# A change to a kernel

A Trainium2 kernel in Tile. Each change is traced through the code before it is run; then its result is given, and at the end why.

## The inputs

From the reference program:

~~~python
D_MODEL = 1024
BATCH = 1
SEQ = 1024
DEPTH = 1
DEC_BATCH = 8
DEC_SEQ = 8
PAST_LEN = 2048
PAGE_SIZE = 128
FOX_HEADS = 8
FOX_HEAD_DIM = 64
GLA_HEADS = 4
GLA_KEY_DIM = 64
GLA_VAL_DIM = 128
GLA_GATE_RANK = 16
GLA_GATE_TAU = 16.0
GLA_CHUNK = 64
Q_BLOCK = 128
FFN_DIM = 2752
NORM_EPS = 1e-6
PROJ_SIZES = (
    FOX_HEADS * FOX_HEAD_DIM,
    FOX_HEADS * FOX_HEAD_DIM,
    FOX_HEADS * FOX_HEAD_DIM,
    FOX_HEADS,
    GLA_HEADS * GLA_KEY_DIM,
    GLA_HEADS * GLA_KEY_DIM,
    GLA_HEADS * GLA_VAL_DIM,
    GLA_HEADS * GLA_VAL_DIM,
    GLA_GATE_RANK,
)
PROJ_WIDTH = sum(PROJ_SIZES)
MIX_WIDTH = FOX_HEADS * FOX_HEAD_DIM + GLA_HEADS * GLA_VAL_DIM
kernel_name = 'fox_gla_parallel_heads_macaron_step'
~~~

The reference program's inputs, by name, type and shape:

~~~text
x_prompt: float32 [1, 1024, 1024]
x_sample: float32 [8, 8, 1024]
cache_k: float32 [1, 160, 128, 8, 64]
cache_v: float32 [1, 160, 128, 8, 64]
cache_logf: float32 [1, 160, 128, 8]
state_gla: float32 [1, 8, 4, 64, 128]
page_table: int32 [8, 16]
ffn1_norm_pre: float32 [1, 1024]
ffn1_w_gu: float32 [1, 1024, 5504]
ffn1_w_down: float32 [1, 2752, 1024]
ffn1_norm_post: float32 [1, 1024]
mix_norm_pre: float32 [1, 1024]
w_in: float32 [1, 1024, 3096]
b_forget: float32 [1, 8]
w_gate_up: float32 [1, 16, 256]
b_gate: float32 [1, 256]
gla_norm: float32 [1, 128]
w_out: float32 [1, 1024, 1024]
mix_norm_post: float32 [1, 1024]
ffn2_norm_pre: float32 [1, 1024]
ffn2_w_gu: float32 [1, 1024, 5504]
ffn2_w_down: float32 [1, 2752, 1024]
ffn2_norm_post: float32 [1, 1024]
~~~

## The kernel

This version passes the check below. Parts that the changes do not touch are left out, as marked.

~~~python
from contextlib import ExitStack
import numpy as np
import concourse.bass as bass
import concourse.tile as tile
from concourse import mybir
from concourse.masks import make_identity
F32 = mybir.dt.float32
F32R = mybir.dt.float32r
I32 = mybir.dt.int32
U8 = mybir.dt.uint8
AF = mybir.ActivationFunctionType
ALU = mybir.AluOpType
AX = mybir.AxisListType
PSUM = bass.MemoryType.PSUM
DRAM = bass.MemoryType.DRAM
P = 128
D = 1024
KB = 8
TP = 1024
TS = 64
T = TP + TS
# ... lines 22 to 27 stand in the diff
GROUPS1 = [[0, 1, 2, 3], [4, 5, 6, 7], [8, 9, 10, 11], [12, 13, 14, 15], [16, 17, 18, 19], [20, 21]]
EPS = 1e-6
NW = 3
NRAWW = 2
NSUMS = 3
NCW = 320
NMM = 3
# ... lines 35 to 42 left out
def run(g):
    for _ in g:
        pass
def together(*gens):
    live = list(gens)
    while live:
# ... lines 49 to 53 left out
class Sums:
    def __init__(self, gate, up, f, first=None):
        self.gate, self.up, self.f = gate, up, f
        self.i = 0 if first is None else first.count
        self.first = first or self
        self.first.count = self.i + 1
    def load(self, s):
        if self.first is self:
            nc = s.nc
            h = KB * P // 2
            lo, hi = slice(0, h), slice(h, 2 * h)
# ... lines 65 to 79 left out
class Feed:
    def __init__(self, step, reqs):
        self.step, self.reqs = step, reqs
        self.raws, self.parts = [], []
        self.taken = self.freed = 0
        self.ahead = NW
    def _raw(self):
# ... lines 87 to 92 left out
        pieces, _ = req
# ... lines 94 to 99 left out
    def _split(self):
# ... lines 101 to 107 left out
        if place is None:
            hi = s.W.tile([P, KB * P], F32R, name=s.uid("wh"), tag="whi", bufs=NW)
            lo = s.W.tile([P, KB * P], F32R, name=s.uid("wl"), tag="wlo", bufs=NW)
        else:
            hi, lo = place()
        s.split(hi[:, :n], lo[:, :n], t[:, :n])
        self.parts.append((hi, lo))
    def pump(self, ahead=None):
        ahead = ahead or self.ahead
        while len(self.parts) < min(len(self.reqs), self.freed + ahead):
            self._split()
        while len(self.raws) < min(len(self.reqs), len(self.parts) + NRAWW):
            self._raw()
        while len(self.raws) < min(len(self.reqs), len(self.parts) + NSUMS) and isinstance(self.reqs[len(self.raws)], Sums):
            self._raw()
    def get(self):
        while len(self.parts) <= self.taken:
            self._split()
        self.taken += 1
        return self.parts[self.taken - 1]
# ... lines 128 to 130 left out
class Part:
    def __init__(self, **kw):
        self.__dict__.update(kw)
    room = rb = end = None
    raw = early = False
    between = {}
class Step:
    def __init__(self, ctx, tc, A, O):
        self.ctx, self.tc, self.nc, self.A, self.O = ctx, tc, tc.nc, A, O
        nc = self.nc
        self.const = ctx.enter_context(tc.tile_pool(name="const", bufs=1))
        self.dram = ctx.enter_context(tc.tile_pool(name="dram", bufs=1, space=DRAM))
        self.n = 0
        self.side, self.quick, self.bg, self.pend = [], [], [], []
        self.ncw, self.ssb, self.xb = NCW, 3, 2
        self.ready = set()
        self.kept, self.later = False, []
# ... lines 148 to 153 stand in the diff
        self.ident = cp.tile([P, P], F32, name="ident")
        make_identity(nc, self.ident)
        self.ones = cp.tile([P, P], F32, name="ones")
        nc.vector.memset(self.ones, 1.0)
        self.mhalf = cp.tile([P, 4], F32, name="mhalf")
        nc.vector.memset(self.mhalf, -0.5)
        self.gain = cp.tile([P, 6, KB], F32, name="gain")
    def uid(self, s):
        self.n += 1
        return f"{s}_{self.n}"
    def split(self, hi, lo, src, noted=False):
        note = self.note if noted else lambda ins: ins
        for ins in (self.nc.scalar.copy(hi, src), self.nc.vector.tensor_tensor(out=lo, in0=src, in1=hi.bitcast(F32), op=ALU.subtract)):
            self.keep(ins)
            note(ins)
    def keep(self, ins):
        if self.kept:
            self.tc.keep_in_program_order(ins)
            self.note(ins)
# ... lines 173 to 178 stand in the diff
        pend, self.pend = self.pend, []
        for fn in pend:
            fn()
    def tick(self, us):
        self.flush()
        self.now += us
        self.step_side()
        self.due += us * self.rate
        while self.due >= 1:
            self.due -= 1
            self.piece()
    def step_side(self, force=False):
        for q in list(self.quick) + self.side[:1]:
            if force or self.now >= q[1]:
                with ExitStack() as st:
                    for ins in self.last.values() if self.pin else ():
                        st.enter_context(self.tc.issue_after(ins))
                    d = next(q[0], self)
                if d is self:
                    (self.quick if q in self.quick else self.side).remove(q)
                else:
                    q[1] = self.now + (d or STEP)
    def beside(self, g, quick=False, begin=False):
        d = next(g, self) if begin else 0.0
        if d is not self:
            (self.quick if quick else self.side).append([g, self.now + (d or 0.0)])
# ... lines 205 to 207 left out
    def in_calm(self):
        while self.kept and not self.calm:
            yield 1.0
    def drain(self, quick=False):
        self.flush()
        while self.quick or (self.side and not quick):
            self.step_side(True)
    def at(self, c0):
        if self.plain:
            return (*self.plain, c0)
        return (*self.ua, c0) if c0 < HALF else (*self.ub, c0 - HALF)
    def mm(self, n):
        return self.pm.tile([P, 512], F32, name=self.uid("mm"), tag="mm", bufs=self.nmm)[:, :n]
    def bank(self, i, n):
        if i < self.nmm:
            return self.mm(n)
        return self.other(n)
    def other(self, n):
        return self.px.tile([P, 512], F32, name=self.uid("mx"), tag="mx", bufs=3)[:, :n]
    def gemm(self, w, c0, n, packed=False):
        nc = self.nc
        hi, lo = w
        xh, xl, o = self.at(c0)
        ps = self.mm(n)
        for k in range(KB):
            s = slice(k * P, k * P + P)
            ops = [(ps, hi[:, s], xh), (ps, hi[:, s], xl), (ps, lo[:, s], xh)]
            if packed:
# ... lines 236 to 242 stand in the diff
        nc = self.nc
        if k < 2:
            sums.append(pool.tile([P, self.ncw], F32, name=self.uid("ss"), tag=f"ss{k}", bufs=self.ssb))
        sq = sums[k] if k < 2 else pool.tile([P, self.ncw], F32, name=self.uid("sq"), tag="sq", bufs=2)
        nc.scalar.activation(out=sq[:, :n], in_=yk, func=AF.Square)
        if k >= 2:
            odd = k % 2 and k < KB - 1
            s = sums[odd][:, :n]
            (nc.gpsimd if odd else nc.vector).tensor_tensor(out=s, in0=s, in1=sq[:, :n], op=ALU.add)
        if k == KB - 2:
            nc.vector.tensor_tensor(out=sums[0][:, :n], in0=sums[0][:, :n], in1=sums[1][:, :n], op=ALU.add)
    def ptile(self, kind):
        tag, bufs = self.banks[kind]
        return self.ps.tile([P, 512], F32, name=self.uid("n" + kind), tag=tag, bufs=bufs)
    def rms(self, sums, n, pool, kind):
        nc = self.nc
        wn = windows(n)
        col = self.ptile(kind)[:, :8]
        for j, o in enumerate(wn):
            nc.tensor.matmul(col[:, 2 * j:2 * j + 2], sums[0][:, o:o + P], self.ones[:, :2], start=True, stop=True)
        return self.rms_col(col, len(wn), pool)
    def rms_col(self, col, m, pool):
# ... lines 265 to 267 left out
        nc.vector.tensor_scalar(vs, col.rearrange("p (j c) -> p j c", c=2)[:, :m, 0], 1.0 / D, EPS, op0=ALU.mult, op1=ALU.add)
        self.pow = nc.gpsimd.tensor_tensor(out=vs, in0=vs, in1=self.mhalf[:, :m], op=ALU.pow).ins
        return vs
    def stat(self, sums, n, pool, out):
        yield self.haste or DREDUCE
        out.append(self.rms(sums, n, pool, "col"))
    def rms_diag(self, vs, pool):
        m = vs.shape[-1]
        dg = pool.tile([P, (self.ncw + P - 1) // P, P], F32, name=self.uid("dg"), tag="dg", bufs=1)
        self.nc.vector.tensor_tensor(out=dg[:, :m], in0=self.ident.unsqueeze(1).to_broadcast([P, m, P]), in1=vs.unsqueeze(2).to_broadcast([P, m, P]), op=ALU.mult)
        return dg
    def rms_rows(self, dg, n):
        rb = self.ptile("rows")
        for j, o in enumerate(windows(n)):
            self.nc.tensor.matmul(rb[:, o:o + P], self.ones, dg[:, j], start=True, stop=True)
        return rb
    def need(self, key):
        while key not in self.ready:
            self.step_side(True)
    def norm(self, y, y0, c0, n, pool, post=None, pre=None, v=None, key=None):
        nc = self.nc
        rows = lambda k: y[:, k, c0 - y0:c0 - y0 + n]
        if v is None:
            sums = []
            for k in range(KB):
                self.square(rows(k), k, n, pool, sums)
            v = [self.rms(sums, n, pool, "col2")]
        if post:
            gi, res, out = post
            xs = []
            def fetch():
                k = 2 * len(xs)
                if k < KB:
                    xs.append(pool.tile([P, 2, self.ncw], F32, name=self.uid("x"), tag="x", bufs=self.xb))
                    nc.sync.dma_start(xs[-1][:, :, :n], res[:, k:k + 2, c0:c0 + n])
            for _ in range(self.xb):
                fetch()
        while not v:
            yield
        yield self.haste / 3 or 2.0
        dg = self.rms_diag(v[0], pool)
# ... lines 309 to 314 stand in the diff
                    yield
                nc.vector.scalar_tensor_tensor(out=rows(k), in0=rows(k), scalar=self.gain[:, gi, k:k + 1], in1=rb[:, :n], op0=ALU.mult, op1=ALU.mult)
                (nc.gpsimd if k % 2 else nc.vector).tensor_tensor(out=rows(k), in0=rows(k), in1=xs[k // 2][:, k % 2, :n], op=ALU.add)
                if k % 2:
                    fetch()
                if k % 4 == 3:
                    s = slice(k - 3, k + 1)
                    nc.sync.dma_start(out[:, s, c0:c0 + n], y[:, s, c0 - y0:c0 - y0 + n])
                if pre is not None:
                    self.square(rows(k), k, n, pool, sums)
            if pre is None:
                self.ready.add((key, c0))
                return
            yield DREDUCE
            v = self.rms(sums, n, pool, "col2")
            yield 1.0
            dg = self.rms_diag(v, pool)
            yield DROWS
        rb = self.rms_rows(dg, n)
        xh, xl, o = self.at(c0)
        for k in range(KB):
            if k and k % 2 == 0:
                yield
            yk = rows(k)
            nc.vector.scalar_tensor_tensor(out=yk, in0=yk, scalar=self.gain[:, pre, k:k + 1], in1=rb[:, :n], op0=ALU.mult, op1=ALU.mult)
            uh, ul = xh[:, k, o:o + n], xl[:, k, o:o + n]
# ... lines 341 to 346 stand in the diff
        tile = lambda: pool.tile([P, 2, self.ncw], F32, name=self.uid("x"), tag="x", bufs=self.xb)[:, :, :n]
        while not self.kept:
            yield 5.0
        self.pin = True
        yield 10.0 if c0 == 0 else 1.0
        sums = []
        for k in range(0, KB, 2):
# ... lines 354 to 357 left out
            for j in range(2):
                self.square(t[:, j], k + j, n, pool, sums)
# ... lines 360 to 362 left out
        v = self.rms(sums, n, pool, "col2")
        yield 3.0
        dg = self.rms_diag(v, pool)
        yield 3.0
        rb = self.rms_rows(dg, n)
        for k in range(0, KB, 2):
            t, x = tile(), tile()
            nc.sync.dma_start(t, raw[:, k:k + 2, c0:c0 + n])
            nc.sync.dma_start(x, res[:, k:k + 2, c0:c0 + n])
            yield 5.0
            yield from self.in_calm()
            for j in range(2):
                nc.vector.scalar_tensor_tensor(out=t[:, j], in0=t[:, j], scalar=self.gain[:, gi, k + j:k + j + 1], in1=rb[:, :n], op0=ALU.mult, op1=ALU.mult)
# ... lines 376 to 378 left out
    def ffn(self, w_gu, w_dn, f):
        nc = self.nc
        hid, sgs, sums = {}, {}, {}
# ... lines 382 to 386 left out
        def gated(t, src, x):
            if f.tanh:
                self.note(nc.scalar.activation(out=t, in_=src, func=AF.Tanh, scale=0.5))
# ... lines 390 to 396 left out
        def rooted(out, src, rb, eng=nc.vector):
            self.note(eng.tensor_tensor(out=out, in0=src, in1=rb, op=ALU.mult))
        def rows(o):
            return None if f.rb is None else f.rb[:, o]
        def release(c0, n, fn):
            held = [] if f.rb is None else [f.hold[c] for c in f.hold if c0 <= c < c0 + n and f.hold[c] is not None]
            held[-1].append(fn) if held else self.soon(fn)
        def sg(hb):
            sgs[hb] = f.H.tile([P, f.n], F32, name=self.uid("sg"), tag="sg", bufs=2)
        def gate(hb, w, c0, n):
            o = slice(c0 - f.b0, c0 - f.b0 + n)
            ps = self.gemm(w, c0, n)
            t, rb = sgs[hb][:, o], rows(o)
            def evac():
                if rb is not None:
                    rooted(t, ps, rb)
                gated(t, ps if rb is None else t, ps)
            release(c0, n, evac)
        def up(hb, w, c0, n):
            o = slice(c0 - f.b0, c0 - f.b0 + n)
            ps = self.gemm(w, c0, n)
            hh, hl = hid[hb]
            t, rb = sgs[hb][:, o], rows(o)
# ... lines 420 to 426 stand in the diff
            o = slice(c0 - f.b0, c0 - f.b0 + n)
            ps = self.gemm(w, c0, n)
            hh, hl = hid[HB_TAIL]
            t, rb = sgs[HB_TAIL][:, o], rows(o)
            def evac():
                x = None
                if f.tanh:
                    x = f.H.tile([P, NCW], F32, name=self.uid("gx"), tag="gx", bufs=1)[64:, :n]
                    nc.scalar.copy(x, ps[:64])
                if rb is not None:
                    rooted(t[64:], ps[:64], rb[:64])
                gated(t[64:], ps[:64] if rb is None else t[64:], x)
                times(t[:64], t[64:], ps[64:])
                if rb is not None:
                    rooted(t[:64], t[:64], rb[:64])
                nc.scalar.copy(hh[:64, o], t[:64])
                nc.scalar.copy(hh[64:, o], t[:64])
                nc.vector.tensor_tensor(out=hl[:64, o], in0=t[:64], in1=hh[:64, o].bitcast(F32), op=ALU.subtract)
                nc.gpsimd.tensor_copy(hl[64:, o], self.zero[64:, :1].to_broadcast([64, n]))
            release(c0, n, evac)
        def down(g, d2, w, wt, c0, n, first, s0=0, sums=None):
            downs(g, [(d2, w, wt, c0, n, s0, sums)], first)
        def downs(g, parts, first):
            pds = {}
            last = g[-1:] if len(g) > 1 else g
            for hbs in ((g[:-1], last) if len(g) > 1 else (g,)):
                for part in parts:
                    d2, w, wt, c0, n, s0, sums = part
                    hi, lo = w
                    o = slice(c0 - f.b0, c0 - f.b0 + n)
                    seq = []
                    for e in range(2):
                        for hb in hbs:
                            i = g.index(hb)
                            hh, hl = hid[hb]
                            s = slice(s0 + (2 * i + e) * P, s0 + (2 * i + e) * P + P)
                            x, xl = hh[:, o], hl[:, o]
                            if hb == HB_TAIL:
                                ops = [(wt[:, e * P:e * P + P], x), (hi[:, s], xl)]
                            else:
                                ops = [(hi[:, s], x), (hi[:, s], xl), (lo[:, s], x)]
                            seq.append(((d2, c0, e), i, ops))
                    for key, i, ops in seq:
# ... lines 470 to 476 stand in the diff
        def evac_down(pds, first, d2, w, wt, c0, n, s0, sums):
            if first and f.room:
                self.need(("sevens", f.b0))
            for e in range(2):
                k = 2 * d2 + e
                yk = f.y[:, k, c0 - f.y0:c0 - f.y0 + n]
                if first:
                    self.note(nc.scalar.copy(yk, pds[d2, c0, e]))
                else:
                    self.note(nc.vector.tensor_tensor(out=yk, in0=yk, in1=pds[d2, c0, e], op=ALU.add))
                if sums is not None and not f.raw:
                    self.square(yk, k, n, f.N, sums)
# ... lines 489 to 494 stand in the diff
                self.beside(f.after(c0, n, v))
        def job_first(g, ws):
            make(g)
            for hb in g:
                sg(hb)
            for i, (c0, n) in enumerate(f.firsts):
                f.first(i)
                if f.room and len(g) == 2 and i == len(f.firsts) - 1 and not f.early:
                    self.beside(sevens(), True)
                tail(ws[0], c0, n)
                if i == len(f.firsts) - 1:
                    self.feed.free(1, NW)
                gate(g[1], ws[1], c0, n)
                up(g[1], ws[2], c0, n)
        def job_gate(g, hb, w, chunks):
            if hb == g[0]:
                make(g)
            if f.room and hb == 2 and HB_TAIL in g and f.rb is None:
                self.beside(sevens(), True)
# ... lines 514 to 519 left out
        def seven(z, w, half, b, done):
            hi, lo = w
# ... lines 522 to 524 left out
            ps = self.mm(n) if z.turn or self.nmm > 3 else self.other(n)
            for k in range(KB // 2):
                s = slice((half * KB // 2 + k) * P, (half * KB // 2 + k + 1) * P)
                ops = [(hi[:, s], xh[:, k]), (hi[:, s], xl[:, k]), (lo[:, s], xh[:, k])]
                for j, (a, x) in enumerate(ops):
                    nc.tensor.matmul(ps, a, x, start=(k == 0 and j == 0), stop=(k == KB // 2 - 1 and j == len(ops) - 1))
                self.tick(len(ops) * n * COL)
# ... lines 532 to 538 left out
        def job_seven(g, hb, i, z, w):
# ... lines 540 to 555 left out
            whole, last = slice(0, 2 * n), hb == g[-1]
# ... lines 557 to 566 left out
            elif i == 2:
                def first(ps):
# ... lines 569 to 571 left out
                seven(z, w, 0, "b21", first)
                def second(ps):
                    add(up[:, a], z.v, ps)
                    if last:
# ... lines 576 to 578 left out
            else:
                def third(ps):
                    add(t[:, b], z.u, ps)
                    if last:
# ... lines 583 to 588 left out
        def sevens():
            n = f.n // 2
            y = f.y
            b11, b12, b21, b22 = [y[:, r, c] for r in (slice(0, 4), slice(4, 8)) for c in (slice(0, n), slice(n, 2 * n))]
            uh, ul, _ = self.at(f.b0)
            f.operands = dict(b11=(uh[:, :4, :n], ul[:, :4, :n]), b21=(uh[:, 4:, :n], ul[:, 4:, :n]), b22=(uh[:, 4:, n:], ul[:, 4:, n:]))
            f.operands.update(f.room())
            for nm, out, p, q in (("t1", b11, b12, b11), ("t3", b12, b22, b12), ("t2", b22, b22, b11), ("t4", b21, b21, b22)):
                for h in (slice(0, 2), slice(2, 4)):
                    with self.tc.issue_after(self.mark):
                        nc.vector.tensor_tensor(out=out[:, h], in0=p[:, h], in1=q[:, h], op=ALU.subtract)
                    yield 1.0
                    hi, lo = f.operands[nm]
                    with self.tc.issue_after(self.mark):
                        self.split(hi[:, h], lo[:, h], out[:, h])
                    yield 1.0
            self.ready.add(("sevens", f.b0))
        f.sevens = sevens
        def job_down(g, d2, w, chunks, final):
            wt = None
# ... lines 609 to 615 stand in the diff
                    s = sums.setdefault(c, [])
                down(g, d2, w, wt, *c, HB_TAIL in g, 0, s)
        def job_last(g, ws, cs):
            self.kept, self.pin, self.haste = False, False, 3.0
            make(g)
# ... lines 621 to 626 stand in the diff
                s = []
                for d2 in range(4):
                    down(g, d2, ws[4 + d2 // 2], None, *c, False, d2 % 2 * 4 * P, s)
        jobs = []
        for g, chunks, kind in f.plan:
            if kind == "jobs":
                jobs += chunks
                continue
            if kind == "first":
                jobs.append(([gu(0), gu(1), gu(2)], lambda *ws, g=g: job_first(g, ws), 1))
                for hb in g[2:]:
                    jobs.append(([gu(2 * hb - 1)], lambda w, g=g, hb=hb, c=chunks: job_gate(g, hb, w, c), 0))
                    jobs.append(([gu(2 * hb)], lambda w, hb=hb, c=chunks: job_up(hb, w, c), 0))
            elif kind == "last":
                up4 = [gu(2 * hb - 1 + i) for hb in g for i in range(2)]
                dn = [[w_dn[d2][:, 2 * P * g[0]:2 * P * (g[-1] + 1)] for d2 in d] for d in ((0, 1), (2, 3))]
                reqs = up4[:3] + [(r, f.place(i)) for i, r in enumerate([up4[3]] + dn)]
                jobs.append((reqs, lambda *ws, g=g, c=chunks: job_last(g, ws, c), 0))
                continue
            elif kind == "sevens":
                for hb in g:
                    z, first = Part(), None
                    for i in range(4):
                        it = Sums(w_gu[2 * hb - 1], w_gu[2 * hb], f, first)
                        first = first or it
                        jobs.append(([it], lambda w, g=g, hb=hb, i=i, z=z: job_seven(g, hb, i, z, w), 0))
            else:
                for hb in g:
                    jobs.append(([gu(2 * hb - 1)], lambda w, g=g, hb=hb, c=chunks: job_gate(g, hb, w, c), 0))
                    jobs.append(([gu(2 * hb)], lambda w, hb=hb, c=chunks: job_up(hb, w, c), 0))
            if g[0] in f.between:
                jobs.append(([], f.between[g[0]], 0))
            fin = kind == "final"
            cs = [c for c in CH if chunks[0][0] <= c[0] < sum(chunks[-1])] if fin and not f.raw else chunks
            ds = []
            if kind == "sevens":
                ds = list(range(3 - len(cs)))
                jobs.append(([[w_dn[d2][:, 2 * P * g[0]:2 * P * (g[-1] + 1)]] for d2 in ds],
# ... lines 665 to 695 left out
class StepA(Step):
# ... lines 697 to 715 left out
    def load_a(self):
        nc, A = self.nc, self.A
        for nm, shape in (("wa2", [P, 256]), ("ba", [P, 2]), ("rst", [P, 256 + TS])):
# ... lines 719 to 728 left out
    def proj_evac(self, u, c0, n, pt):
        nc, O, st = self.nc, self.O, self.st
# ... lines 731 to 737 left out
        elif u < U_GATE:
            i = u - U_FQ if u < U_FK else u - U_FK
            dst = self.qs if u < U_FK else self.ks
            hi, lo = st(F32R), st(F32R)
# ... lines 742 to 788 left out
    def gates(self, c0, n, pt):
        nc, O = self.nc, self.O
# ... lines 791 to 823 left out
        gs = st()
# ... lines 825 to 851 left out
        for s, ah in enumerate((self.st(F32R), self.st(F32R))):
            if s == 0:
                hi = ah
# ... lines 855 to 860 left out
    def past_bias(self, pool, room):
        nc, A = self.nc, self.A
# ... lines 863 to 879 left out
        for h in range(0, 8, 4):
            hi, lo = [self.st(F32R)[:, :4 * P].rearrange("p (h t) -> p h t", t=P) for _ in range(2)]
# ... lines 882 to 892 left out
    def fetch_page(self, n, kind, p, t):
        nc, A = self.nc, self.A
# ... lines 895 to 905 left out
    def first_pages(self, XR):
        nc, A = self.nc, self.A
# ... lines 908 to 918 left out
    def sample(self, X, ps):
        nc, A = self.nc, self.A
# ... lines 921 to 1089 left out
        for _ in range(LEAD):
# ... lines 1091 to 1107 left out
class StepB(StepA):
    def setup_b(self, B, w):
        nc, A = self.nc, self.A
        cst = lambda nm, shape, dt=F32: B.tile(shape, dt, name=self.uid(nm), tag=nm, bufs=1)
        for nm, shape, dt in (("gnorm", [P, 1], F32), ("bsel", [TS, NB], F32)):
# ... lines 1113 to 1144 left out
        return self.ps.tile(list(shape) or [P, 512], F32, name=self.uid(nm), tag="aux", bufs=self.naux)
# ... lines 1146 to 1165 left out
    def fox_scores(self, c, i, ld, B, w):
        nc = self.nc
        ka, kb, qa, qb, _ = ld
# ... lines 1169 to 1173 left out
        for o in range(0, n, 512):
            m = min(512, n - o)
            end = o + m == n
# ... lines 1177 to 1195 left out
    def fox_out(self, c, h, v, pT, B, put):
# ... lines 1197 to 1201 left out
        last = q0 // P + 1
# ... lines 1203 to 1263 left out
        for _ in range(GLOAD):
# ... lines 1265 to 1276 left out
        for _ in range(GPOOL):
# ... lines 1278 to 1337 left out
    def gla_post(self, ti, put, B):
        nc, A = self.nc, self.A
# ... lines 1340 to 1393 left out
        dg = gt("gsq", (P, 4, P))
        nc.vector.tensor_tensor(out=dg[:n, :, :n], in0=self.ident[:n, :n].unsqueeze(1).to_broadcast([n, 4, n]), in1=rv[:n].unsqueeze(2).to_broadcast([n, 4, n]), op=ALU.mult)
        yield
        rb = self.aux("rb", P, 4, P)
# ... lines 1398 to 1421 left out
    def proj_jobs(self, units, chunks, hook=None):
        def job(j, u, w):
            if hook is not None:
                hook(j)
            if u == U_GATE:
                hi, lo = [t.rearrange("p (k m) -> p k m", m=P) for t in w]
# ... lines 1428 to 1431 left out
    def wout_jobs(self, chunks, f):
# ... lines 1433 to 1446 left out
        for c in chunks:
            cs = c if isinstance(c, list) else [c]
            parts = [(p0, m, []) for p0, m in cs]
# ... lines 1450 to 1454 left out
    def pool(self, name, keep=False, **kw):
        st = self.ctx if keep else ExitStack()
        return st.enter_context(self.tc.tile_pool(name=name, bufs=1, reuse_waits="tile", **kw)), st.close
    def second(self, p4):
        nc = self.nc
        self.ps, closep = self.pool("psX", space=PSUM)
# ... lines 1461 to 1467 left out
        self.ps, closep = self.pool("psB1", space=PSUM)
# ... lines 1469 to 1487 left out
        self.ps, _ = self.pool("ps5", keep=True, space=PSUM)
        self.banks = dict(col=("col", 1), col2=("col", 1), rows=("rows", 1))
        self.ncw, self.ssb, self.xb = NCW, 3, XB
        R, _ = self.pool("R", keep=True, side="right")
        self.ub = [R.tile([P, KB, H1N], F32R, name=f"ub2{i}") for i in range(2)]
        p4.y = R.tile([P, KB, H1N], F32, name="y1")
        p4.R = R
        for c0, n in CH[2:]:
            s = slice(c0 - HALF, c0 - HALF + n)
            nc.sync.dma_start(p4.y[:, :, s], self.mixd[:, :, s])
        for _ in range(4):
            yield
        for c0, n in CH[2:]:
            s = slice(c0 - HALF, c0 - HALF + n)
            for a in range(0, KB, 2):
                self.split(self.ub[0][:, a:a + 2, s], self.ub[1][:, a:a + 2, s], p4.y[:, a:a + 2, s])
                yield
    def whole(self):
        tc, nc, A, O = self.tc, self.nc, self.A, self.O
        self.setup_a()
        self.y0d = self.dram.tile([P, KB, HALF], F32, name="y0d")
        self.h1 = self.dram.tile([P, KB, T], F32, name="h1")
        self.h2 = self.dram.tile([P, KB, T], F32, name="h2")
# ... lines 1511 to 1513 left out
        self.W, _ = self.pool("W", keep=True)
        UA, _ = self.pool("UA", keep=True)
        self.ua = [UA.tile([P, KB, HALF], F32R, name=f"ua{i}") for i in range(2)]
        flata = [u.rearrange("p k n -> p (k n)") for u in self.ua]
        UB, close_ub = self.pool("UB", side="right")
# ... lines 1519 to 1521 left out
        self.ps, close_ps = self.pool("ps1", space=PSUM)
        self.naux = 1
        F, close_f = self.pool("F")
        y0 = F.tile([P, KB, HALF], F32, name="y0")
        y1 = F.tile([P, KB, H1N], F32, name="y1")
        G = GROUPS
        MID = [(0, 512), (512, 256), (768, 320)]
        def sums(f, room, old, first=lambda: None):
            m, n = KB // 2 * f.n // 2, f.n // 2
            def rooms():
                cut = lambda r, i: [t[:, i * m:i * m + m].rearrange("p (k n) -> p k n", k=KB // 2) for t in r]
                more = [f.H.tile([P, m], F32R, name=f"t4{i}", tag=f"t4{i}", bufs=1) for i in range(2)] if f.n > HALF else room
                return {f"t{i + 1}": cut(room, i) if i < 3 else cut(more, i % (4 if more is room else 3)) for i in range(4)}
            def olds():
                first()
                y, h = old().rearrange("p k n -> p (k n)"), KB * P // 2
                f.temps = [y[:, 4 * h + i * n:4 * h + i * n + n] for i in range(3)]
                return y[:, :2 * h], y[:, 2 * h:3 * h], y[:, 3 * h:4 * h]
# ... lines 1540 to 1562 stand in the diff
                    nc.scalar.activation(out=t, in_=yk, func=AF.Square)
                for a, b in ((0, 2), (1, 3), (4, 5), (6, 7)):
                    if k == b:
                        (nc.vector if a > 3 else nc.gpsimd).tensor_tensor(out=sq[a], in0=sq[a], in1=sq[b], op=ALU.add)
            return [sq[a] for a in (0, 1, 4, 6)]
        def begin(feed):
# ... lines 1569 to 1578 stand in the diff
            feed._split()
            feed._raw()
            self.keep(fetch0(1, 0, 4))
            fetch0(1, 4, 4)
            self.kept = False
            for i in (1, 5):
                nc.vector.tensor_scalar(self.gain[:, i, :], self.gain[:, i, :], 0.5, None, op0=ALU.mult)
# ... lines 1586 to 1588 left out
        def roots0():
            for i, (c0, n) in enumerate(CH[:2]):
                with ExitStack() as st:
                    for ins in (self.pow, copy.ins) if i else ():
                        st.enter_context(self.tc.issue_after(ins))
# ... lines 1594 to 1596 left out
                col = self.ptile("col2")[:, :8]
                for a, t in enumerate(sq):
                    for j, o in enumerate(wn):
# ... lines 1600 to 1602 left out
                dg = self.rms_diag(v, F)
# ... lines 1604 to 1608 left out
                rb = self.rms_rows(dg, n)
                copy = nc.scalar.copy(rbs[:, c0:c0 + n], rb[:, :n])
                if i == 0:
                    self.kept = True
                    self.keep(copy)
                    plain0(1, range(KB // 2, KB))
                    self.kept = False
                    self.ready.add("plain")
                held, f1a.hold[c0] = f1a.hold[c0], None
                for fn in held:
                    fn()
                done0.append(c0)
# ... lines 1621 to 1635 stand in the diff
                self.beside(roots0(), True, True)
                self.beside(scale0())
                self.beside(rows1())
            else:
                self.need("plain")
        def next0():
            self.flush()
            for c in CH[:2]:
                self.need(("f1", c[0]))
            self.plain = f1a.rb = None
            self.beside(f1a.sevens(), True)
        v1 = {c: [] for c in CH[2:]}
        def rows1():
            while not self.kept:
                yield 5.0
            yield 20.0
            for k in range(0, KB, 2):
                nc.sync.dma_start(y1[:, k:k + 2], A["xT"][:, k:k + 2, HALF:])
                yield 10.0
            for (c0, n), v in v1.items():
                s = []
                for k in range(KB):
                    if k % 2 == 0:
                        yield from self.in_calm()
                    self.square(y1[:, k, c0 - HALF:c0 - HALF + n], k, n, F, s)
# ... lines 1661 to 1664 left out
                v.append(self.rms(s, n, F, "col2"))
        def next1():
            self.kept = self.pin = False
            for c in CH[2:]:
                self.beside(self.norm(y1, HALF, *c, F, pre=0, key="f1", v=v1[c]))
        def ahead1():
            self.flush()
            for c in CH[2:]:
# ... lines 1673 to 1682 left out
        def plan1(chunks, then, m, G=G):
# ... lines 1684 to 1687 left out
        f1a.rb, f1a.hold = rbs, {c: [] for c, _ in CH[:2]}
        f1b = Part(b0=HALF, n=H1N, y=y1, y0=HALF, H=F, N=F, tanh=False, firsts=CH[2:], first=lambda i: self.need(("f1", CH[3][0])), early=True,
                   plan=plan1(MID[1:], next2, 5),
                   after=lambda c0, n, v: self.norm(y1, HALF, c0, n, F, (1, A["xT"], self.h1), 2, v, "p"))
# ... lines 1692 to 1717 left out
        def start3():
# ... lines 1719 to 1729 left out
            Y, _ = self.pool("Y0", keep=True)
            p3.y = Y.tile([P, KB, HALF], F32, name="y0")
# ... lines 1732 to 1743 left out
            def first():
# ... lines 1745 to 1758 left out
        p4 = Part()
        def mid3():
# ... lines 1761 to 1763 left out
            f2.H, p4.close = self.pool("H")
            XR, p4.close_pages = self.pool("XR")
# ... lines 1766 to 1769 left out
        jobs += j3[:UNITS1] + [([], mid3, 0)] + self.wout_jobs([CH[:2]], w0) + j3[UNITS1:]
        f2 = Part(b0=0, n=HALF, y0=0, tanh=True, firsts=CH[:2],
                  first=lambda i: self.need(("f2", CH[i][0])))
        def start4():
            self.drain(True)
            self.need(("f2", CH[1][0]))
# ... lines 1776 to 1779 left out
            self.bg, self.due = [self.second(p4)], 0.0
        def mid4():
            self.finish_bg()
            f2.N = w1.N = f3.N = p4.R
            w1.y = f3.y = p4.y
        w1 = Part(y0=HALF, after=lambda c0, n, v: self.norm(p4.y, HALF, c0, n, p4.R, (3, self.h1, self.h2), 4, v, "f2"))
        def after2(c0, n):
            nc.sync.dma_start(self.y0d, p3.y)
            for c in CH[:2]:
                self.beside(self.later_norm(self.y0d, *c, p4.R, (5, self.h2, O["yT"])))
            self.ready.add("spilt")
        f2.raw = True
        f2.after = after2
        H0 = MID[:1]
        f2.plan = [(G[0], H0, "first")] + [(g, H0, "mid") for g in G[1:INSERT]]
        f2.plan += [(None, [([], mid4, 0)] + self.wout_jobs(CH[2:], w1), "jobs")]
        f2.plan += [(g, H0, "mid") for g in G[INSERT:6]] + [(G[6], H0, "final")]
# ... lines 1797 to 1805 stand in the diff
            p4.close()
            ahead(NW)
            f3.H, _ = self.pool("H2", keep=True)
            self.px, _ = self.pool("px", keep=True, space=PSUM)
        jobs.append(([], start5, 0))
# ... lines 1811 to 1816 stand in the diff
    return np.ascontiguousarray(t.T.reshape(d // P, P, n).transpose(1, 0, 2))
def blk(w):
    k, n = w.shape
    return np.ascontiguousarray(w.reshape(k // P, P, n // P, P).transpose(2, 1, 0, 3).reshape(n // P, P, k))
def ffn_w(wgu, wd):
    F = wd.shape[0]
    g, u = wgu[:, :F], wgu[:, F:]
# ... lines 1824 to 1827 left out
    w1 = blk(np.concatenate(cols, axis=1))
    tail = wd[nf * P:]
    rows = np.concatenate([tail, tail, wd[:nf * P]], axis=0)
    w2 = rows.reshape(nf + 1, P, 4, 256).transpose(2, 1, 0, 3).reshape(4, P, (nf + 1) * 256)
    return w1, np.ascontiguousarray(w2)
NU=25
def win(w):
    o=np.cumsum([0,512,512,512,8,256,256,512,512,16])
    fq,fk,fv,ff,gq,gk,gv,gg,ga=[w[:,o[i]:o[i+1]] for i in range(9)]
    gate=np.zeros((w.shape[0],128),w.dtype); gate[:,:16]=ga; gate[:,32:40]=ff
    return blk(np.concatenate([fq,fk,gate,fv,gg,gq,gk,gv],axis=1))
def consts():
    c={}
    i=np.arange(128)
    c['later']=((i[:,None]//16==i[None]//16)&(i[:,None]%16>i[None]%16)).astype(np.float32)
    t=np.arange(64); s_,q_=i[:,None,None]//16%2,i[:,None,None]%8; p_=np.arange(4)[None,:,None]
    c['smask']=np.where((t//8==2*p_+s_)&(t%8<=q_),0,-1e30).astype(np.float32)
    r=np.ones((128,256+64),np.float32); r[:,0:256:128]=0; r[:,256::8]=0; c['rst']=r
    s=np.zeros((128,128),np.float32)
# ... lines 1847 to 1851 left out
    lm=np.zeros((128,7,128),np.int32)
    for l,m in enumerate((64,32,16,8,4,2,1)):
        lm[:,l,:]=(i[:,None]//(2*m)==i[None]//(2*m))&(i[:,None]%(2*m)<m)&(i[None]%(2*m)>=m)
    c['lmask']=lm
    c['cmask']=np.where(i[None]<=i[:,None],0,-1e30).astype(np.float32)
    b=np.zeros((64,8),np.float32)
    for a in range(8): b[8*a:8*a+8,a]=1
    c['bsel']=b
    return c
def cache(ck,cv,cl,pt):
    ck=ck[0][:,::-1]; cv=cv[0][:,::-1]; cl=cl[0][:,::-1]
    n=ck.shape[0]
    k=np.ascontiguousarray(ck.reshape(n,128,4,128).transpose(0,3,2,1)).reshape(n,128,512)
    v=np.ascontiguousarray(cv).reshape(n,128,512)
# ... lines 1866 to 1875 stand in the diff
    r['wout']=blk(i['w_out'][0])
    r['wa2']=np.ascontiguousarray(i['w_gate_up'][0]); r['ba']=np.ascontiguousarray(i['b_gate'][0].reshape(2,128).T); r['bf']=np.ascontiguousarray(i['b_forget'].reshape(8,1))
    r['gnorm']=np.ascontiguousarray(i['gla_norm'].reshape(128,1))
    r['state']=np.ascontiguousarray(i['state_gla'][0].reshape(8,2,128,128).transpose(0,2,1,3))
# ... lines 1880 to 1886 stand in the diff
    sp=lambda a,*s:(c(a[:1024]).reshape(1,1,1024,*s),c(a[1024:1088]).reshape(1,8,8,*s))
    kp,ks=sp(k,8,64); vp,vs=sp(v,8,64); lp,ls=sp(lf,8)
    return (c(y[:1024]).reshape(1,1024,1024),c(y[1024:]).reshape(8,8,1024),kp,vp,lp,c(r['gp'].transpose(1,0,2)).reshape(1,1,4,64,128),
            ks,vs,ls,c(r['gs'].transpose(0,2,1,3)).reshape(1,8,4,64,128))
def kernel(**inputs):
    import concourse.bacc as bacc
    from concourse.bass_utils import run_bass_kernel_spmd
    arrays = prep({k: np.asarray(v) for k, v in inputs.items()})
    nc = bacc.Bacc("TRN2", target_bir_lowering=False, num_devices=1)
    A = {n: nc.dram_tensor("in_" + n, a.shape, mybir.dt.from_np(a.dtype), kind="ExternalInput").ap() for n, a in arrays.items()}
    O = {n: nc.dram_tensor("out_" + n, s, mybir.dt.from_np(np.dtype(d)), kind="ExternalOutput").ap() for n, (s, d) in OUTS.items()}
    with tile.TileContext(nc) as tc:
        with ExitStack() as ctx:
            StepB(ctx, tc, A, O).whole()
    res = run_bass_kernel_spmd(nc, [{"in_" + n: a for n, a in arrays.items()}], core_ids=[0])
    return finish({n: res.results[0]["out_" + n] for n in OUTS})
~~~

## The check

Each version is built for the chip and then run in the instruction-level simulator with its race detector on. The run must end, and the outputs must be finite and agree with the reference within bounds. A version can fail by a data race, a semaphore race, a deadlock, NaN or inf, wrong values, a read of memory that it has not written, or a refusal by the build. The simulator fills memory that was never written with NaN and refuses most reads of bytes that still belong to an earlier tile. Tile gives a tile its slot at its first write; tiles of one tag take their slots in the order in which the code first writes them, while other ready work may be reordered; a deadlock over slots is found when the kernel is built.

## Change 1, to the kernel above

~~~diff
--- before.py
+++ after.py
@@ -22,6 +22,7 @@
 HALF = 512
 H1N = T - HALF
 CH = [(0, 256), (256, 256), (512, 256), (768, 320)]
+LASTN = 256
 NHB = 22
 HB_TAIL = 0
 GROUPS = [[0, 1], [2, 3, 4, 5], [6, 7, 8, 9], [10, 11, 12, 13], [14, 15, 16, 17], [18, 19], [20, 21]]
@@ -148,6 +149,7 @@
         self.last, self.pin = {}, True
         self.calm, self.haste = False, 0.0
         self.plain, self.begin = None, lambda feed: None
+        self.held = False
         self.rate = self.due = self.now = 0.0
         self.banks = dict(col=("col", 1), col2=("col", 1), rows=("rows", 1))
         cp = self.const
@@ -173,6 +175,11 @@
     def note(self, ins):
         self.last[ins.ins.engine] = ins.ins
         return ins
+    def matmul(self, *a, **kw):
+        ins = self.nc.tensor.matmul(*a, **kw)
+        if self.held:
+            self.tc.keep_in_program_order(ins)
+            self.held = False
     def soon(self, fn):
         self.pend.append(fn)
     def flush(self):
@@ -236,7 +243,7 @@
                 ops = [(ps[:64], hi[:, s][:, :64], xl), ops[0]]
                 ops = ops if k else ops[::-1]
             for j, (out, a, x) in enumerate(ops):
-                nc.tensor.matmul(out, a, x[:, k, o:o + n], start=(k == 0 and j == 0), stop=(k == KB - 1 and j == len(ops) - 1))
+                self.matmul(out, a, x[:, k, o:o + n], start=(k == 0 and j == 0), stop=(k == KB - 1 and j == len(ops) - 1))
             self.tick(len(ops) * n * COL)
         return ps
     def square(self, yk, k, n, pool, sums):
@@ -309,6 +316,7 @@
         yield self.haste / 3 or DROWS
         if post:
             rb = self.rms_rows(dg, n)
+            self.held = self.haste > 0
             sums = []
             for k in range(KB):
                 if k and k % 2 == 0:
@@ -341,6 +349,37 @@
             nc.scalar.copy(uh, yk)
             (nc.gpsimd if k % 2 else nc.vector).tensor_tensor(out=ul, in0=yk, in1=uh.bitcast(F32), op=ALU.subtract)
         self.ready.add((key, c0))
+    def end_begin(self, e):
+        nc = self.nc
+        spare = [u[:, 6:8].rearrange("p a n -> p (a n)").bitcast(F32).rearrange("p (k n) -> p k n", n=e.n) for u in self.ua]
+        m = spare[0].shape[1]
+        for i, t in enumerate(spare):
+            nc.sync.dma_start(t, e.res[:, i * m:i * m + m, e.c0:e.c0 + e.n])
+        e.res = [spare[k // m][:, k % m] for k in range(KB)]
+        e.dg = self.W.tile([P, KB, P], F32, name="gdiag", tag="wraw", bufs=NRAWW)
+        nc.gpsimd.tensor_tensor(out=e.dg, in0=self.ident.unsqueeze(1).to_broadcast([P, KB, P]), in1=self.gain[:, e.gi, :].unsqueeze(2).to_broadcast([P, KB, P]), op=ALU.mult)
+    def end_norm(self, e):
+        nc = self.nc
+        parts = [(b, h) for h in range(2) for b in range(e.n // P)]
+        tile = lambda tag: [self.W.tile([P, D], F32, name=self.uid(tag), tag=tag, bufs=NW) for _ in range(e.n // P)]
+        v = self.rms(e.sums, e.n, e.pool, "col2")
+        xt, out = tile("whi"), tile("wlo")
+        for b, h in parts:
+            ps = self.mm(512)
+            for i in range(4):
+                nc.tensor.transpose(ps[:, i * P:i * P + P], e.res[4 * h + i][:, b * P:b * P + P], self.ident)
+            nc.scalar.copy(xt[b][:, 512 * h:512 * h + 512], ps)
+        yt = []
+        for j, (b, h) in enumerate(parts):
+            ps = self.other(512) if j < 3 else self.mm(512)
+            for k in range(4 * h, 4 * h + 4):
+                o = e.c0 - e.y0 + b * P
+                nc.tensor.matmul(ps[:, k % 4 * P:k % 4 * P + P], e.y[:, k, o:o + P], e.dg[:, k], start=True, stop=True)
+            yt.append(ps)
+        for (b, h), ps in zip(parts, yt):
+            o = slice(512 * h, 512 * h + 512)
+            nc.vector.scalar_tensor_tensor(out=out[b][:, o], in0=ps, scalar=v[:, b:b + 1], in1=xt[b][:, o], op0=ALU.mult, op1=ALU.add)
+            nc.sync.dma_start(e.out[b * P:b * P + P, o], out[b][:, o])
     def later_norm(self, raw, c0, n, pool, post):
         nc = self.nc
         gi, res, out = post
@@ -420,7 +459,7 @@
             def evac():
                 self.mark = self.note(times(t, t, ps)).ins
                 if rb is not None:
-                    rooted(t, t, rb, nc.gpsimd if n == HALF else nc.vector)
+                    rooted(t, t, rb, nc.gpsimd if n == HALF and hb == 2 else nc.vector)
                 self.split(hh[:, o], hl[:, o], t, True)
             release(c0, n, evac)
         def tail(w, c0, n):
@@ -470,7 +509,7 @@
                         if key not in pds:
                             pds[key] = self.bank(len(pds), n)
                         for j, (a, x) in enumerate(ops):
-                            nc.tensor.matmul(pds[key], a, x, start=(i == 0 and j == 0), stop=(i == len(g) - 1 and j == len(ops) - 1))
+                            self.matmul(pds[key], a, x, start=(i == 0 and j == 0), stop=(i == len(g) - 1 and j == len(ops) - 1))
                         self.tick(len(ops) * n * COL)
                     if hbs is last:
                         self.soon(lambda part=part: evac_down(pds, first, *part))
@@ -489,6 +528,9 @@
             if sums is not None and d2 == 3:
                 if f.raw:
                     f.after(c0, n)
+                    return
+                if f.end and c0 == f.end.c0:
+                    f.end.sums = sums
                     return
                 v = []
                 self.beside(self.stat(sums, n, f.N, v), True)
@@ -609,7 +651,7 @@
             if HB_TAIL in g:
                 wt = f.H.tile([P, 2 * P], F32R, name=self.uid("wt"), tag="wt", bufs=2)
                 nc.scalar.copy(wt[:64, :], w[0][:64, :2 * P].bitcast(F32))
-                nc.vector.tensor_copy(wt[64:, :], w[1][64:, :2 * P].bitcast(F32))
+                nc.scalar.copy(wt[64:, :], w[1][64:, :2 * P].bitcast(F32))
             for c in chunks:
                 s = None
                 if final:
@@ -621,6 +663,10 @@
             for hb in g:
                 sg(hb)
             for c in cs:
+                if f.end and c[0] == f.end.c0:
+                    self.end_begin(f.end)
+                    while self.side:
+                        self.step_side(True)
                 for i, hb in enumerate(g):
                     gate(hb, ws[2 * i], *c)
                     up(hb, ws[2 * i + 1], *c)
@@ -1540,23 +1586,24 @@
             f.room, f.old = rooms, olds
         rbs = y1[:, 0, :HALF]
         self.plain = [u[:, :, :HALF] for u in self.ub]
+        flat1 = y1.rearrange("p k n -> p (k n)")
+        x0 = [flat1[:, HALF + i * KB * 256:HALF + (i + 1) * KB * 256].rearrange("p (k n) -> p k n", n=256) for i in range(2)]
         def fetch0(i, k, m):
-            s = slice(CH[i][0], sum(CH[i]))
-            return nc.sync.dma_start(y0[:, k:k + m, s], A["xT"][:, k:k + m, s])
+            return nc.sync.dma_start(x0[i][:, k:k + m], A["x0"][i, :, k:k + m])
         def plain0(i, ks=range(KB)):
             s = slice(CH[i][0], sum(CH[i]))
             for k in ks:
                 hi, lo = [u[:, k, s] for u in self.plain]
-                self.keep(nc.scalar.activation(out=hi, in_=y0[:, k, s], func=AF.Copy, scale=self.gain[:, 0, k:k + 1]))
-                self.keep(nc.vector.scalar_tensor_tensor(out=lo, in0=y0[:, k, s], scalar=self.gain[:, 0, k:k + 1], in1=hi.bitcast(F32), op0=ALU.mult, op1=ALU.subtract))
+                self.keep(nc.scalar.activation(out=hi, in_=x0[i][:, k], func=AF.Copy, scale=self.gain[:, 0, k:k + 1]))
+                self.keep(nc.vector.scalar_tensor_tensor(out=lo, in0=x0[i][:, k], scalar=self.gain[:, 0, k:k + 1], in1=hi.bitcast(F32), op0=ALU.mult, op1=ALU.subtract))
         def squares0(i):
-            s, n = slice(CH[i][0], sum(CH[i])), CH[i][1]
+            n = CH[i][1]
             sq = []
             for k in range(KB):
                 tag, bufs = [("ss0", self.ssb), ("ss1", self.ssb), ("sq", 2)][k // 3]
                 t = F.tile([P, self.ncw], F32, name=self.uid("sq"), tag=tag, bufs=bufs)[:, :n]
                 sq.append(t)
-                yk = y0[:, k, s]
+                yk = x0[i][:, k]
                 if k < 4:
                     nc.gpsimd.tensor_tensor(out=t, in0=yk, in1=yk, op=ALU.mult)
                 else:
@@ -1569,10 +1616,9 @@
             self.kept = True
             nc.scalar.activation(out=rbs[:, :1], in_=self.zero, func=AF.Silu)
             nc.scalar.dma_start(self.gain, A["gains"])
-            fetch0(0, 0, 2)
+            fetch0(0, 0, 4)
             feed._raw()
-            self.keep(fetch0(0, 2, 2))
-            fetch0(0, 4, 4)
+            self.keep(fetch0(0, 4, 4))
             feed._raw()
             feed._split()
             plain0(0)
@@ -1621,15 +1667,15 @@
         def scale0():
             while len(done0) < 2:
                 yield 1.0
-            for c0, n in CH[:2]:
+            for i, (c0, n) in enumerate(CH[:2]):
                 s = slice(c0, c0 + n)
                 for k in range(KB):
                     yk, uh, ul = y0[:, k, s], self.ua[0][:, k, s], self.ua[1][:, k, s]
-                    nc.vector.scalar_tensor_tensor(out=yk, in0=yk, scalar=self.gain[:, 0, k:k + 1], in1=rbs[:, s], op0=ALU.mult, op1=ALU.mult)
+                    nc.vector.scalar_tensor_tensor(out=yk, in0=x0[i][:, k], scalar=self.gain[:, 0, k:k + 1], in1=rbs[:, s], op0=ALU.mult, op1=ALU.mult)
                     nc.scalar.copy(uh, yk)
-                    (nc.gpsimd if k % 2 else nc.vector).tensor_tensor(out=ul, in0=yk, in1=uh.bitcast(F32), op=ALU.subtract)
+                    nc.gpsimd.tensor_tensor(out=ul, in0=yk, in1=uh.bitcast(F32), op=ALU.subtract)
                     if k % 2:
-                        yield 2.5
+                        yield 2.0
                 self.ready.add(("f1", c0))
         def first1(i):
             if i == 0:
@@ -1797,9 +1843,10 @@
         jobs.append(([], start4, 0))
         jobs += self.ffn(A["wgu2"], A["wd2"], f2)
         f3 = Part(b0=HALF, n=H1N, y0=HALF, tanh=False, firsts=CH[2:],
-                  plan=[(G[0], MID[1:], "first")] + [(g, MID[1:], "sevens") for g in G[1:6]] + [(G[6], [(HALF, 320), (HALF + 320, 256)], "last")],
+                  plan=[(G[0], MID[1:], "first")] + [(g, MID[1:], "sevens") for g in G[1:6]] + [(G[6], [(HALF, T - LASTN - HALF), (T - LASTN, LASTN)], "last")],
                   place=lambda i: lambda: [u[:, 2 * i:2 * i + 2].rearrange("p a n -> p (a n)") for u in self.ua],
-                  after=lambda c0, n, v: self.norm(p4.y, HALF, c0, n, p4.R, (5, self.h2, O["yT"]), None, v))
+                  after=lambda c0, n, v: self.norm(p4.y, HALF, c0, n, p4.R, (5, self.h2, O["yT"]), None, v),
+                  end=Part(c0=T - LASTN, n=LASTN, y0=HALF, gi=5, res=self.h2, out=O["yL"]))
         sums(f3, flata, lambda: p3.y, lambda: self.need("spilt"))
         f3.first = lambda i: self.need(("f2", CH[2 + i][0]))
         def start5():
@@ -1811,6 +1858,8 @@
         jobs += self.ffn(A["wgu2"], A["wd2"], f3)
         self.work(jobs)
         self.drain()
+        f3.end.y, f3.end.pool = p4.y, p4.R
+        self.end_norm(f3.end)
 def tokT(a):
     t = a.reshape(-1, a.shape[-1])
     n, d = t.shape
@@ -1866,10 +1915,11 @@
     l=np.ascontiguousarray(cl.transpose(0,2,1)).reshape(n,1024)
     return dict(ck=k,cv=v,clf=l,pt_col=np.ascontiguousarray(pt.reshape(128,1)),pt_row=np.ascontiguousarray(pt.reshape(1,128)))
 f='float32'
-OUTS={'yT':((128,8,1088),f),'kT':((4,128,1088),f),'vT':((4,128,1088),f),'logf':((9,128,8),f),'gp':((128,2,128),f),'gs':((8,128,2,128),f)}
+OUTS={'yT':((128,8,832),f),'yL':((256,1024),f),'kT':((4,128,1088),f),'vT':((4,128,1088),f),'logf':((9,128,8),f),'gp':((128,2,128),f),'gs':((8,128,2,128),f)}
 def prep(i):
     x=np.concatenate([i['x_prompt'].reshape(1024,1024),i['x_sample'].reshape(64,1024)])
     r={'xT':tokT(x),'win':win(i['w_in'][0])}
+    r['x0']=np.ascontiguousarray(r['xT'][:,:,:512].reshape(128,8,2,256).transpose(2,0,1,3))
     g=np.stack([i[k][0] for k in ('ffn1_norm_pre','ffn1_norm_post','mix_norm_pre','mix_norm_post','ffn2_norm_pre','ffn2_norm_post')])
     r['gains']=np.ascontiguousarray(g.reshape(6,8,128).transpose(2,0,1))
     for n in '12': r['wgu'+n],r['wd'+n]=ffn_w(i[f'ffn{n}_w_gu'][0],i[f'ffn{n}_w_down'][0])
@@ -1880,7 +1930,7 @@
     r.update(consts()); r.update(cache(i['cache_k'],i['cache_v'],i['cache_logf'],i['page_table']))
     return r
 def finish(r):
-    y=r['yT'].transpose(2,1,0).reshape(1088,1024)
+    y=np.concatenate([r['yT'].transpose(2,1,0).reshape(832,1024),r['yL']])
     un=lambda a:a.transpose(2,0,1).reshape(1088,8,64)
     k,v=un(r['kT']),un(r['vT']); lf=r['logf'].reshape(-1,8)
     c=np.ascontiguousarray
~~~

### Trace

1. The hunks in order:
   - `LASTN = 256`.
   - `self.held = False` and a `matmul` wrapper that marks one TensorE instruction, used in `gemm` and `downs`.
   - `norm` sets `held`.
   - `end_begin` and `end_norm` are new. They touch `ua` rows 6:8, tags `wraw`, `whi`, `wlo`, PSUM tags `mm`, `mx`, `col`, and DRAM `yL`.
   - `up` moves one `rooted` call to VectorE; `evac_down` stores `f.end.sums`; a `wt` copy moves to ScalarE; `job_last` calls `end_begin`.
   - The opening stages x in `x0`, views of `y1`, from a new input `A["x0"]`. `scale0` becomes the writer of `y0`.
   - The plan of `f3` uses `LASTN`, and `end=Part(...)` is added.
   - `end_norm` is called after `drain`; outputs `yT` and `yL`, `prep` and `finish` change.

2. `x0` geometry. `y1` is [128, 8, 576], so `flat1` has 4608 columns. `x0[0]` covers 512..2560 and `x0[1]` covers 2560..4608, which ends exactly at the limit. `rbs = y1[:, 0, :HALF]` is columns 0..512. The three regions are disjoint. `r['x0']` is (128,8,2,256) transposed by (2,0,1,3), giving (2,128,8,256). `A["x0"][i, :, k:k+m]` is therefore [128, m, 256], matching `x0[i][:, k:k + m]`.

3. Is every byte of `x0` written before it is read? `fetch0(0, 0, 4)` and `fetch0(0, 4, 4)` fill half 0 before `plain0(0)`. The unchanged `fetch0(1, 0, 4)` and `fetch0(1, 4, 4)` fill half 1 in the same `begin`. `plain0`, `squares0` and `scale0` all take `x0[i][:, k]`.

   `y0` no longer comes from DRAM. `scale0` writes `y0[:, k, s]` for k = 0..7 in each 256-column half before adding that half's `("f1", c0)`. `next0` needs both keys before it starts `f1a.sevens()`, which is the printed reader of the normed rows. Closed on the printed lines; lines 1594 to 1608 are left out.

4. Could `rows1` overwrite `x0` too soon? It loads `y1[:, k:k + 2]`, over both `rbs` and `x0`. It is queued after `scale0` with `self.beside(scale0())` then `self.beside(rows1())`, and `step_side` advances only `self.side[:1]`, so `scale0` is exhausted first. Its last read of `x0[1][:, 7]` is traced before the first `y1` load, and the overlapping write is ordered behind it by Tile. `rows1` also starts with `while not self.kept`, as it already had to for `rbs`. No stale read.

5. `scale0` on GpSimd: `ul`, `yk` and `uh` are all SBUF. In `up`, `rooted(t, t, rb, ...)` on either engine is SBUF only. The `wt` copy is ScalarE, SBUF to SBUF on partitions 64..127. All are legal.

6. `held`. `haste` becomes 3.0 in `job_last`, so the norm of chunk (512, 320) sets `held` after `rms_rows`. The next `self.matmul` is then kept in program order. Can this cycle? That matmul may be mid-group in `gemm`, because `tick` runs the norm between k blocks. What must precede it are earlier lines: the `rows` matmuls, which need `dg`, which needs `v`, which needs the sums. None of these depends on a later matmul, so the order asked for is the traced one. The wrapper returns nothing, and both callers discard the result.

7. The forced loop in `job_last`: `while self.side: self.step_side(True)`. Could it spin? `later_norm` begins `while not self.kept: yield 5.0`, and `job_last` has set `kept` False, so a `later_norm` not yet past that line would never finish. The old end of the kernel has the same condition: `self.drain()` loops on `self.side` with `kept` False after `job_last`, and it terminates. No line printed between `job_last` and `drain` sets `kept` again, so no generator stuck there was on the list.

   A norm of the 512 chunk waits at `while not v`, but `step_side` also steps `quick`, which holds its `stat`. If its `evac_down` is still in `pend`, the norm is not yet in `side` and simply runs later. `in_calm` passes when `kept` is False. The loop ends.

8. `end_begin` places `spare` in `ua` rows 6:8: 2×512 = 1024 columns, viewed as 4×256, so m = 4. The two halves give eight k. `f.place(i)` for i = 0..2 uses rows 0..5, so the down weights are untouched.

   The sevens' `t3` lies at columns 2304..3456 (m = 1152) and overlaps rows 6:8, which start at 3072. All sevens groups G[1:6] precede the "last" group, so their matmul reads are traced earlier and the DMA waits for them. `e.res` is `h2[:, 4i:4i+4, 832:1088]`, written by the norm of `w1` for CH[3], before `f3` begins. `e.res` is read before being rebound to the list. Closed.

9. `e.dg` is [128, 8, 128] fp32 under `wraw` and takes a slot. `job_last` receives all its weight parts split, and it is the last job, so no raw is waiting. The tile line of `wraw` is left out. The GpSimd product reads `ident` and `gain[:, 5, :]`, both SBUF, as [P, 8, P].

10. The sums. For c0 = 832 every d2 calls `square` for k = 0..7 into the shared list `s`. At k = 6 `sums[1]` joins `sums[0]`, and k = 7 adds to `sums[0]`. With d2 == 3, `f.end.sums = sums` is followed by the context `return`, so no second norm writes outside `yT`. For raw parts the added `return` keeps the earlier path. Other parts have `end = None` from `Part`. `self.drain()` flushes `pend` first, so `sums` exists before `end_norm`. `e.y` and `e.pool` are set just before the call.

11. `end_norm`. `windows(256)` should give two columns, so v is [128, 2], matching `v[:, b:b + 1]`. `whi` and `wlo` tiles are 1024 fp32, as before, two of three slots each; the old weights' last readers are traced earlier. The transposes turn [features, 128 tokens] into tokens by features, column i·128 of half h.

    The diagonal product takes `e.y[:, k, 320 + 128b : ...]` as stationary, at most column 576 = the width of `y1`. Four `start=True` matmuls share a bank: the Trainium skill's PSUM page says `first_mm` clears bits and not data, and none of these accumulate, so all four regions survive.

12. PSUM slots there: four `mm` tiles in turn, each released by its ScalarE copy. Then three `mx` tiles and one `mm`, with three `mx` slots. The VectorE reads follow the four products, and none needs a fifth slot. `scalar_tensor_tensor` has one PSUM tensor input, `ps`, and SBUF `xt`; the skill allows one. Result: gain·y·rstd + residual, with gain 5 already halved in `begin`. This is the formula of `norm`.

13. Outputs. `T - LASTN - HALF` = 320, so `norm` writes `yT` columns 512..832, `later_norm` 0..512, and `yL` rows 0..256 are tokens 832..1087. `finish` concatenates 832 + 256 = 1088 rows. Feature order k·128 + p agrees in both parts.

14. No fault follows from the printed lines. The riskiest new access is `x0` inside `y1`, later overwritten by `rows1`; the FIFO `self.side[:1]` closes it. Remaining doubt lies in the unseen `wraw` line and in the builder's handling of one kept matmul. The forecast is a pass.

Verdict before the run: it passes the check (chance of passing: 80 in 100).

### Result

The version passed the check.

## Why change 1 passed

A near version read memory that it had not written, or went out of bounds:

~~~text
RuntimeError: Attempt to read data for sbuf tensor ua0_99 (id: 13) accessed memory that's partially uninitialized
~~~

From that version to this one:

~~~diff
--- before.py
+++ after.py
@@ -1673,7 +1673,6 @@
                     yk, uh, ul = y0[:, k, s], self.ua[0][:, k, s], self.ua[1][:, k, s]
                     nc.vector.scalar_tensor_tensor(out=yk, in0=x0[i][:, k], scalar=self.gain[:, 0, k:k + 1], in1=rbs[:, s], op0=ALU.mult, op1=ALU.mult)
-                    if i == 0 or k >= KB // 2:
-                        nc.scalar.copy(uh, yk)
-                        nc.gpsimd.tensor_tensor(out=ul, in0=yk, in1=uh.bitcast(F32), op=ALU.subtract)
+                    nc.scalar.copy(uh, yk)
+                    nc.gpsimd.tensor_tensor(out=ul, in0=yk, in1=uh.bitcast(F32), op=ALU.subtract)
                     if k % 2:
                         yield 2.0
~~~

The place most easily broken is `self.ua`, which `scale0` fills. Once `next0` sets `self.plain` to None, `at` gives `(*self.ua, c0)` for columns below 512, so every one of the 8 rows of both tiles must be written. In this version `nc.scalar.copy(uh, yk)` and the GpSimd subtract run for each `k` in both 256-column halves, and `("f1", c0)` is added only after a half is complete.

The near version skipped both for `i` = 1 and `k` below `KB // 2`: rows 0 to 3, columns 256 to 512. Its author may have relied on `sevens`, whose `f.operands` take only `b11`, `b21` and `b22` from `self.at`; the skipped block is `b12`, which `sevens` takes from `y`. The run shows that something else reads it: the message names `ua0_99` and "partially uninitialized". It does not name the reader. Likely it is `x[:, k, o:o + n]` in `gemm` over the 512-wide chunk, whose rows 0 to 3 would be half written; the plan of `f1a` is not printed.

The deciding rule, most reads need written bytes, comes from the checker and the message. `x0` inside `y1` also holds, since `self.side[:1]` finishes `scale0` before `rows1`.

On a chip. No chip run of this version is shown, and a pass in the simulator leaves that open.

The trace in hindsight. The forecast was right. Steps 3 and 4 decided it: `x0` is filled before use, and `rows1` overwrites `y1` only after `scale0` ends. Step 3 followed `y0` through `scale0` but never asked whether `ua` is complete, which is what the near run tests. Step 9 rested on the left-out `wraw` line, step 11 on the unprinted `windows`, and step 3 left open the unprinted lines among 1594 to 1608 (1597 to 1599 and 1603 are printed). The pass settles that the `wraw` slot, the kept matmul and the forced loop in `job_last` do not deadlock the build.

To carry over. When a change alters the loop that fills a shared operand tile, list every reader by the block it covers, including the ordinary `gemm` reads through `at` and not only the special operands, and check that each block is written.
